# Index-score and attention-score products moved from plain fp32 matmuls to three fp32r passes over split high and low operands

A Trainium2 kernel in raw Bass, reviewed for correctness before it was run.

## The reference

~~~python
import math
import jax, jax.numpy as jnp
from jax import lax
import numpy as np
D_MODEL = 1024
BATCH = 1
SEQ = 512
DEPTH = 1
D_MIX = D_MODEL
M_HEADS = 4
M_DH = D_MODEL // 8
M_WIDTH = M_HEADS * M_DH
CONV_W = 4
CHUNK = 64
A_HEADS = 8
A_DH = D_MODEL // 16
A_WIDTH = A_HEADS * A_DH
IDX_HEADS = 8
IDX_DH = 64
TOPK_MAX = 256
Q_BLOCK = 128
P_HEADS = 8
N_KEYS = 128
N_EXPERTS = N_KEYS * N_KEYS
P_DK = 128
P_TOPK = 16
P_TOK_BLOCK = 128
EPS = 1e-6
_COL_SIZES = (M_WIDTH, M_WIDTH, M_WIDTH, M_WIDTH, M_HEADS, M_HEADS,
              A_WIDTH, A_DH, A_DH, IDX_HEADS * IDX_DH, IDX_DH, IDX_HEADS)
D_IN = 4 * M_WIDTH + 2 * M_HEADS + A_WIDTH + 2 * A_DH + IDX_HEADS * IDX_DH + IDX_DH + IDX_HEADS
F_GATE_OFFSET = 4 * M_WIDTH + M_HEADS
kernel_name = "hymba_mlstm_dsa_peer_block"
def _rmsnorm(x, g):
    xf = x.astype(jnp.float32)
    y = xf * lax.rsqrt(jnp.mean(xf * xf, axis=-1, keepdims=True) + EPS)
    return (y * g.astype(jnp.float32)).astype(x.dtype)
def _headnorm(h, g):
    B, T, H, d = h.shape
    return _rmsnorm(h, g.reshape(H, d)).reshape(B, T, H * d)
def _split_cols(z):
    parts, off = [], 0
    for n in _COL_SIZES:
        parts.append(z[..., off:off + n])
        off += n
    return parts
def _causal_conv(x, w):
    T = x.shape[1]
    xp = jnp.pad(x, ((0, 0), (CONV_W - 1, 0), (0, 0)))
    out = xp[:, 0:T] * w[0]
    for j in range(1, CONV_W):
        out = out + xp[:, j:j + T] * w[j]
    return out
def _mlstm(q, k, v, i_pre, f_pre):
    B, T, H, Dk = q.shape
    Dv = v.shape[-1]
    NC = T // CHUNK
    def to_chunks(a):
        a = a.astype(jnp.float32).reshape((B, NC, CHUNK, H) + a.shape[3:])
        return jnp.moveaxis(a, 3, 1)
    q = to_chunks(q) * (Dk ** -0.5)
    k = to_chunks(k)
    v = to_chunks(v)
    ig = to_chunks(i_pre)
    b = jnp.cumsum(jax.nn.log_sigmoid(to_chunks(f_pre)), -1)
    b_last = b[..., -1]
    causal = jnp.tril(jnp.ones((CHUNK, CHUNK), dtype=bool))
    log_d = jnp.where(causal, b[..., :, None] - b[..., None, :] + ig[..., None, :], -jnp.inf)
    a = b_last[..., None] - b + ig
    m_loc = jnp.max(a, axis=-1)
    w_loc = jnp.exp(a - m_loc[..., None])
    kv = jnp.einsum('bhcsd,bhcse->bhcde', k * w_loc[..., None], v)
    ks = jnp.einsum('bhcs,bhcsd->bhcd', w_loc, k)
    def step(carry, inp):
        C, n, m = carry
        bl, ml, kvc, ksc = inp
        m_new = jnp.maximum(bl + m, ml)
        dec = jnp.exp(bl + m - m_new)
        inj = jnp.exp(ml - m_new)
        C_new = dec[..., None, None] * C + inj[..., None, None] * kvc
        n_new = dec[..., None] * n + inj[..., None] * ksc
        return (C_new, n_new, m_new), (C, n, m)
    init = (jnp.zeros((B, H, Dk, Dv), jnp.float32),
            jnp.zeros((B, H, Dk), jnp.float32),
            jnp.zeros((B, H), jnp.float32))
    xs = (jnp.moveaxis(b_last, 2, 0), jnp.moveaxis(m_loc, 2, 0),
          jnp.moveaxis(kv, 2, 0), jnp.moveaxis(ks, 2, 0))
    _, (C0, n0, m0) = lax.scan(step, init, xs)
    C0 = jnp.moveaxis(C0, 0, 2)
    n0 = jnp.moveaxis(n0, 0, 2)
    m0 = jnp.moveaxis(m0, 0, 2)
    m_inter = b + m0[..., None]
    m_t = jnp.maximum(m_inter, jnp.max(log_d, axis=-1))
    w_inter = jnp.exp(m_inter - m_t)
    s = jnp.einsum('bhctd,bhcsd->bhcts', q, k) * jnp.exp(log_d - m_t[..., None])
    num = (jnp.einsum('bhcts,bhcse->bhcte', s, v)
           + w_inter[..., None] * jnp.einsum('bhctd,bhcde->bhcte', q, C0))
    den = jnp.sum(s, axis=-1) + w_inter * jnp.einsum('bhctd,bhcd->bhct', q, n0)
    h = num / jnp.maximum(jnp.abs(den), jnp.exp(-m_t))[..., None]
    return jnp.moveaxis(h, 1, 3).reshape(B, T, H, Dv)
def _dsa(q, k, v, qi, ki, wi):
    B, T, H, dh = q.shape
    n_sel = min(TOPK_MAX, T // 4)
    NB = T // Q_BLOCK
    idx_scale = (IDX_DH ** -0.5) * (IDX_HEADS ** -0.5)
    att_scale = dh ** -0.5
    key_pos = jnp.arange(T)
    def blocks(a):
        return jnp.moveaxis(a.reshape((B, NB, Q_BLOCK) + a.shape[2:]), 1, 0)
    def block(args):
        qb, qib, wib, tb = args
        rel = jax.nn.relu(jnp.einsum('bqhd,bsd->bqhs', qib, ki))
        score = jnp.einsum('bqhs,bqh->bqs', rel, wib).astype(jnp.float32) * idx_scale
        admissible = key_pos[None, :] <= tb[:, None]
        score = jnp.where(admissible[None], score, -jnp.inf)
        _, idx = lax.top_k(score, n_sel)
        kg = jax.vmap(lambda kk, ii: kk[ii])(k, idx)
        vg = jax.vmap(lambda vv, ii: vv[ii])(v, idx)
        s = jnp.einsum('bqhd,bqkd->bqhk', qb, kg).astype(jnp.float32) * att_scale
        ok = idx <= tb[None, :, None]
        s = jnp.where(ok[:, :, None, :], s, -jnp.inf)
        p = jax.nn.softmax(s, axis=-1).astype(vg.dtype)
        return jnp.einsum('bqhk,bqkd->bqhd', p, vg)
    out = lax.map(block, (blocks(q), blocks(qi), blocks(wi), key_pos.reshape(NB, Q_BLOCK)))
    return jnp.moveaxis(out, 0, 1).reshape(B, T, H, dh)
def _peer(h, w_q, sub_keys, u_tab, v_tab):
    B, T, D = h.shape
    n_tok = B * T
    xt = h.reshape(n_tok, D)
    qry = (xt @ w_q).reshape(n_tok, P_HEADS, 2, P_DK // 2)
    s = jnp.einsum('nhpd,hpkd->nhpk', qry, sub_keys).astype(jnp.float32)
    s1, i1 = lax.top_k(s[:, :, 0], P_TOPK)
    s2, i2 = lax.top_k(s[:, :, 1], P_TOPK)
    cand = (s1[..., :, None] + s2[..., None, :]).reshape(n_tok, P_HEADS, P_TOPK * P_TOPK)
    cidx = (i1[..., :, None] * N_KEYS + i2[..., None, :]).reshape(n_tok, P_HEADS, P_TOPK * P_TOPK)
    top, pos = lax.top_k(cand, P_TOPK)
    eidx = jnp.take_along_axis(cidx, pos, axis=-1).reshape(n_tok, P_HEADS * P_TOPK)
    gate = jax.nn.softmax(top, axis=-1).reshape(n_tok, P_HEADS * P_TOPK).astype(h.dtype)
    nb = n_tok // P_TOK_BLOCK
    def block(args):
        xb, eb, gb = args
        a = jnp.einsum('nd,nkd->nk', xb, u_tab[eb])
        return jnp.einsum('nk,nkd->nd', gb * jax.nn.gelu(a, approximate=False), v_tab[eb])
    out = lax.map(block, (xt.reshape(nb, P_TOK_BLOCK, D),
                          eidx.reshape(nb, P_TOK_BLOCK, P_HEADS * P_TOPK),
                          gate.reshape(nb, P_TOK_BLOCK, P_HEADS * P_TOPK)))
    return out.reshape(B, T, D)
def setup_inputs(seed: int = 0) -> dict:
    key = jax.random.key(seed)
    ks = jax.random.split(key, 20)
    f32 = jnp.float32
    D = D_MODEL
    nrm = lambda k, s: jax.random.normal(k, s, f32)
    x = nrm(ks[0], (BATCH, SEQ, D))
    c = nrm(ks[1], (BATCH, D))
    w_ada = nrm(ks[2], (DEPTH, D, 6 * D)) * (0.5 * D ** -0.5)
    b_ada = nrm(ks[3], (DEPTH, 6 * D)) * 0.02
    norm1_g = 1.0 + 0.02 * nrm(ks[4], (DEPTH, D))
    w_in = nrm(ks[5], (DEPTH, D, D_IN)) * D ** -0.5
    f_bias = jnp.linspace(3.0, 6.0, M_HEADS, dtype=f32)
    b_in = (0.02 * nrm(ks[6], (DEPTH, D_IN))).at[:, F_GATE_OFFSET:F_GATE_OFFSET + M_HEADS].add(f_bias)
    conv_qk = nrm(ks[7], (DEPTH, CONV_W, 2 * M_WIDTH)) * CONV_W ** -0.5
    out_norm_m = 1.0 + 0.02 * nrm(ks[8], (DEPTH, M_WIDTH))
    out_norm_a = 1.0 + 0.02 * nrm(ks[9], (DEPTH, A_WIDTH))
    w_out = nrm(ks[10], (DEPTH, D_MIX, D)) * D_MIX ** -0.5
    norm2_g = 1.0 + 0.02 * nrm(ks[11], (DEPTH, D))
    w_peer_q = nrm(ks[12], (DEPTH, D, P_HEADS * P_DK)) * D ** -0.5
    peer_sub_keys = nrm(ks[13], (DEPTH, P_HEADS, 2, N_KEYS, P_DK // 2)) * (P_DK // 2) ** -0.5
    peer_u = nrm(ks[14], (DEPTH, N_EXPERTS, D)) * D ** -0.5
    peer_v = nrm(ks[15], (DEPTH, N_EXPERTS, D)) * P_HEADS ** -0.5
    final_g = 1.0 + 0.02 * nrm(ks[16], (D,))
    return {"x": x, "c": c, "w_ada": w_ada, "b_ada": b_ada, "norm1_g": norm1_g,
            "w_in": w_in, "b_in": b_in, "conv_qk": conv_qk, "out_norm_m": out_norm_m,
            "out_norm_a": out_norm_a, "w_out": w_out, "norm2_g": norm2_g,
            "w_peer_q": w_peer_q, "peer_sub_keys": peer_sub_keys, "peer_u": peer_u,
            "peer_v": peer_v, "final_g": final_g}
def reference(x, c, w_ada, b_ada, norm1_g, w_in, b_in, conv_qk, out_norm_m, out_norm_a,
              w_out, norm2_g, w_peer_q, peer_sub_keys, peer_u, peer_v, final_g):
    B, T, _ = x.shape
    for l in range(DEPTH):
        ada = jax.nn.silu(c) @ w_ada[l] + b_ada[l]
        sh1, sc1, g1, sh2, sc2, g2 = jnp.split(ada, 6, axis=-1)
        h = _rmsnorm(x, norm1_g[l]) * (1.0 + sc1[:, None]) + sh1[:, None]
        z = h @ w_in[l] + b_in[l]
        mq, mk, mv, mo, mi, mf, aq, ak, av, iq, ik, iw = _split_cols(z)
        qk = jax.nn.silu(_causal_conv(jnp.concatenate([mq, mk], axis=-1), conv_qk[l]))
        mq, mk = qk[..., :M_WIDTH], qk[..., M_WIDTH:]
        hm = _mlstm(mq.reshape(B, T, M_HEADS, M_DH), mk.reshape(B, T, M_HEADS, M_DH),
                    mv.reshape(B, T, M_HEADS, M_DH), mi, mf)
        hm = _headnorm(hm, out_norm_m[l]).astype(x.dtype) * jax.nn.sigmoid(mo)
        ha = _dsa(aq.reshape(B, T, A_HEADS, A_DH), ak, av,
                  iq.reshape(B, T, IDX_HEADS, IDX_DH), ik, iw)
        ha = _headnorm(ha, out_norm_a[l]).astype(x.dtype)
        y = jnp.concatenate([hm, ha], axis=-1) @ w_out[l]
        x = x + g1[:, None] * y
        h2 = _rmsnorm(x, norm2_g[l]) * (1.0 + sc2[:, None]) + sh2[:, None]
        x = x + g2[:, None] * _peer(h2, w_peer_q[l], peer_sub_keys[l], peer_u[l], peer_v[l])
    return _rmsnorm(x, final_g)
_drawn_inputs = setup_inputs
def setup_inputs(seed=0):
    import zlib
    import numpy as np
    out = dict(_drawn_inputs(seed))
    spreads = {}
    factors = {'norm1_g': 4.634,
     'out_norm_m': 79.053,
     'out_norm_a': 49.317,
     'norm2_g': 25.204,
     'final_g': 26.175}
    for name, (base, spread) in spreads.items():
        noise = np.random.default_rng([zlib.crc32(name.encode()), seed]).standard_normal(out[name].shape)
        drawn = base * np.exp(spread * noise) if base else spread * noise
        out[name] = __import__('jax').numpy.asarray(drawn.astype(out[name].dtype))
    for name, factor in factors.items():
        out[name] = (out[name] * factor).astype(out[name].dtype)
    return out
~~~

## The kernel before

This version passed the check below.

Parts that the change does not touch are left out, as marked.

~~~python
import concourse.bass as bass
from concourse import mybir
from contextlib import ExitStack
D = 1024
T = 512
P = 128
KB = D // P
NT = T // P
CONV_W = 4
M_HEADS, M_DH = 4, 128
A_HEADS, A_DH = 8, 64
IDX_HEADS = 8
N_SEL = 128
P_HEADS, N_KEYS, P_TOPK = 8, 128, 16
EPS = 1e-6
Z_IQ, Z_IK, Z_MISC, Z_MQ, Z_MK, Z_AQ, Z_AK, Z_MV, Z_MO = 0, 4, 5, 6, 10, 14, 18, 19, 23
Z_TILES = 27
Z_HEAD = 6
ADA_HEAD, ADA_CHUNKS = 8, 24
ADA_DVE = 5
MISC_MI, MISC_IW, MISC_MF, MISC_AV = 0, 8, 32, 64
C_C, C_BADA, C_N1, C_BIN, C_CONV = 0, 8, 56, 64, 91
C_OUTN, C_N2, C_FG, C_END = 123, 131, 139, 147
GROUPS = 4
GI = N_KEYS // GROUPS
UNIT = 512
RAW_SLOTS, SPLIT_SLOTS = 4, 2
ZU, OU, QU, EU = 2 * Z_TILES, 2 * KB, 2 * KB, 2 * GI
UNITS = ZU + OU + QU + 2 * GROUPS * EU
GATE_SCALE = 2.0 ** 15
GT = 8
NEG, TAKEN = -1e30, -3e30
# ... lines 33 to 75 left out
def build_layer(nc, x_t, cols_in, wada_in, stream_in, keys_in, out):
    fp32, fp32r, u32, fp16 = mybir.dt.float32, mybir.dt.float32r, mybir.dt.uint32, mybir.dt.float16
    ALU, ACT, AX = mybir.AluOpType, mybir.ActivationFunctionType, mybir.AxisListType
    ds = bass.ds
    ORDER, FIRST = stream_order()
    x2_dram = nc.dram_tensor("x2_dram", [P, KB, T], fp32, kind="Internal").ap()
    part_dram = nc.dram_tensor("part_dram", [GROUPS - 1, KB, P, T], fp32, kind="Internal").ap()
    BASE = 16512
# ... lines 84 to 93 left out
    raw = at("raw", [P, RAW_SLOTS, UNIT], A0 + 32768)
    w_hi = at("w_hi", [P, SPLIT_SLOTS, UNIT], A0 + 40960, fp32r)
    w_lo = at("w_lo", [P, SPLIT_SLOTS, UNIT], A0 + 45056, fp32r)
    B0 = A0 + 49152
    c_hi = at("c_hi", [P, SPLIT_SLOTS, T], B0, fp32r)
    c_lo = at("c_lo", [P, SPLIT_SLOTS, T], B0 + 4096, fp32r)
# ... lines 100 to 116 left out
    def fa(name, shape, offset, dt=fp32):
        return at(name, shape, 4 * offset, dt)
    def fb(name, shape, offset, dt=fp32):
        return at(name, shape, B0 + 4 * offset, dt)
    x = fa("x", [P, KB, T], 0)
    z = fa("z", [P, Z_TILES, T], 4096)
    ada_w0 = fa("ada_w0", [P, ADA_HEAD, KB, 256], 16384)
    ada_acc0 = fa("ada_acc0", [P, ADA_HEAD, 256], 12800)
    ada_w = fa("ada_w", [P, 3, KB, 256], 17920)
    qk = fa("qk", [P, 2 * M_HEADS, T], 24064)
    mask = fa("mask", [P, 1280], 28160)
    score = fa("score", [P, 1152], 29440)
    relu = fa("relu", [P, 2, T], 30592)
    misc_t = fa("misc_t", [P, NT, P], 31616)
    emm = fa("emm", [P, NT, M_HEADS], 32128)
    wcol = fa("wcol", [P, NT, M_HEADS], 32144)
    den = fa("den", [P, NT, M_HEADS], 32160)
    hrs = fa("hrs", [P, NT, M_HEADS], 32176)
    ada_acc = fb("ada_acc", [P, 2, 256], 6200)
    best8 = fb("best8", [P, 3 * 8], 6144)
    s_max = fa("s_max", [P, 4], 32192)
    s_sum = fa("s_sum", [P, 4], 32200)
    s_neg = fa("s_neg", [P, 4], 32208)
    o_rs = fa("o_rs", [P, NT, A_HEADS], 32216)
    v_aug = fa("v_aug", [P, NT, M_HEADS, M_DH + 1], 4096 + T * Z_IQ)
    decay = [fa(f"decay{n}", [P, 1280], o) for n, o in enumerate((29440, 19984, 21264))]
    num = fa("num", [P, NT, M_HEADS, M_DH + 1], 17920)
    hm = fa("hm", [P, NT, M_HEADS, M_DH], 4096 + T * Z_MQ)
    hm2 = fa("hm2", [P, NT, M_HEADS, M_DH], 4096 + T * Z_MK)
    h_tmp = fa("h_tmp", [P, KB, T], 4096)
    rstd = fa("rstd", [P, T], 4096 + T * KB)
    sq = fa("sq", [P, KB, T], 4096 + T * (KB + 1))
    prob = fb("prob", [P, 3, T], 0)
    prob_t = fb("prob_t", [P, 2, NT, P], 1536)
    att = fa("att", [P, NT, A_HEADS, A_DH], 24064)
    att2 = fb("att2", [P, A_HEADS, A_DH], 2560)
    rows = fb("rows", [P, 5, T], 3072)
    R_LF, R_B, R_W, R_MX, R_M = range(5)
    sel = fb("sel", [P, M_HEADS, P], 5632)
    q_t = fa("q_t", [P, P_HEADS, T], 4096)
    s12 = fa("s12", [P, P_HEADS, NT, 2, N_KEYS], 16384)
    keys = fa("keys", [P, P_HEADS, 2 * N_KEYS], 24576)
    best = fa("best", [P, NT * P_HEADS, 2, P_TOPK], 26624)
    best_iu = fa("best_iu", [P, NT * P_HEADS, 2, P_TOPK], 27648, u32)
# ... lines 161 to 163 left out
    gsum = fa("gsum", [P, NT * P_HEADS], 30720)
    best_if = fb("best_if", [P, NT * P_HEADS, 2, P_TOPK], 0)
    pos_f = fb("pos_f", [P, 2, NT * P_HEADS, P_TOPK], 1024)
    pick = fa("pick", [P, P_HEADS, P_TOPK, P_TOPK], 16384)
    slot_t = fa("slot_t", [P, 3, NT * P_HEADS * P_TOPK], 18432)
# ... lines 169 to 172 left out
    bank = [nc.alloc_psum_tensor(f"bank{i}", [P, 512], fp32) for i in range(8)]
    ctx = ExitStack()
    with ctx:
        names = {}
        def S(name):
            if name not in names:
                names[name] = ctx.enter_context(nc.semaphore(name))
            return names[name]
        raw_ready = [S(f"raw_ready{i}") for i in range(RAW_SLOTS)]
        block = ctx.enter_context(nc.Block())
        tile_bank = bank[0:2]
        gate_bank = bank[2:4]
        sum_bank = bank[4:8]
        def ada_loads(c):
            return (c - ADA_HEAD) // 3 + 1
        ADA_BESIDE = list(range(1, 8)) + list(range(10, 16)) + [19, 23, Z_TILES - 1]
        HM_TR = (8, 9, 11, 12)
        ATT_TR = 2 * A_HEADS
        def att_bank(t):
            return bank[t % 2] if t < NT - 1 else bank[2]
        SILU_AFTER = {15: (0, 1), 16: (2, 3), 17: (4, 5), Z_TILES - 2: (6, 7)}
        POOL_ADA_TILES = (14, 18, 22)
        POOL_ADA = 30
        V_TR = Z_MV + 3
        TILE0 = {("z", 0): 0, ("o", 0): Z_TILES, ("q", 0): Z_TILES + KB}
        for g in range(GROUPS):
            TILE0["u", g] = Z_TILES + 2 * KB + g * GI
        @block.sync
        def _(sp):
            sp.wait_ge(S("x_in"), 16)
            for c in range(ADA_HEAD):
                sp.dma_start(ada_w0[:, c, :, :], wada_in[c]).then_inc(S(f"ada_head{c}"), 16)
            for n in range(RAW_SLOTS):
                sp.dma_start(raw[:, n, :], stream_in[n]).then_inc(raw_ready[n], 16)
            def refill(n, slot):
                sp.wait_ge(S("w_split"), n - (RAW_SLOTS - 1))
                src = stream_in[n] if isinstance(n, int) else stream_in[ds(n, 1), :, :].rearrange("a p f -> (a p) f")
                sp.dma_start(raw[:, slot, :], src).then_inc(raw_ready[slot], 16)
            def refills(first, end):
# ... lines 212 to 239 left out
            refills(at + 4 * KB, UNITS)
        def coef_lows(eng, own, subtract, g, other=None, halfway=(), beside=None, begun=None):
            first, buf = FIRST["v", g], (g % 2) * GI
            def clow(k, s, i1):
# ... lines 244 to 273 left out
        def _(pool):
            own = Steps(pool, S("pool_own"))
            own.do(pool.memset(ones[:, :], 1.0))
            own.do(pool.memset(ident[:, :], 0.0))
            own.do(pool.affine_select(out=ident[:, :], in_=ident[:, :], compare_op=ALU.not_equal, fill=1.0, base=0,
                                      pattern=[[-1, P]], channel_multiplier=1))
            own.do(pool.iota(iota[:, :], pattern=[[1, N_KEYS]], base=0, channel_multiplier=0,
                             allow_small_or_imprecise_dtypes=True))
            own.do(pool.iota(key_rep[:, :, :], pattern=[[1, N_KEYS], [0, GT]], base=0, channel_multiplier=0,
                             allow_small_or_imprecise_dtypes=True))
            own.do(pool.memset(sel[:, :, :], 0.0))
            own.do(pool.affine_select(out=sel[:, :, :], in_=sel[:, :, :], compare_op=ALU.not_equal, fill=-1.0, base=0,
                                      pattern=[[-1, M_HEADS], [0, P]], channel_multiplier=1))
            pool.sem_inc(S("consts"), 1)
            def norm_low(n):
                for k in range(KB // 2):
                    pool.wait_ge(S("h_high"), KB * n + k + 1)
                    pool.tensor_tensor(hs_lo[:, k, :], h_tmp[:, k, :], hs_hi[:, k, :].bitcast(fp32), ALU.subtract
                                       ).then_inc(S("h_low"), 1)
            def low(n, slot):
                pool.wait_ge(S("w_high"), n + 1)
                pool.tensor_tensor(w_lo[:, slot % SPLIT_SLOTS, :], raw[:, slot % RAW_SLOTS, :],
                                   w_hi[:, slot % SPLIT_SLOTS, :].bitcast(fp32), ALU.subtract).then_inc(S("w_split"), 1)
            def lows(first, count):
                with pool.Fori(0, count // 4) as i:
                    for u in range(4):
                        low(i * 4 + (first + u), first + u)
                for n in range(first + count // 4 * 4, first + count):
                    low(n, n)
            pool.wait_ge(S("rstd0"), 1)
            pool.wait_ge(S("x_in"), 16)
            for k in range(KB):
                own.did(pool.tensor_tensor(h_tmp[:, k, :], x[:, k, :], rstd[:, :], ALU.mult))
            own.settle()
            pool.sem_inc(S("x_scaled"), 1)
            low(0, 0)
            low(1, 1)
            norm_low(0)
            own.do(pool.memset(mask[:, 0:P], 0.0))
            pool.affine_select(out=mask[:, 0:P], in_=mask[:, 0:P], compare_op=ALU.is_ge, fill=NEG, base=0,
                               pattern=[[-1, P]], channel_multiplier=1).then_inc(S("mask0"), 1)
            lows(2, POOL_ADA - 2)
            for n in range(ZU + 2 - POOL_ADA):
                low(POOL_ADA + n, POOL_ADA + n)
                c, k = ADA_CHUNKS - 3 + n // KB, n % KB
                if c < ADA_CHUNKS:
                    w, acc = ada_w[:, c % 3, :, :], ada_acc[:, c % 2, :]
                    if k == 0:
                        continue
                    if k == 1:
                        pool.wait_ge(S("ada_scaled"), ADA_HEAD + c - (ADA_CHUNKS - 3) + 1)
                        pool.wait_ge(S("ada_used"), c - 1)
                    else:
                        own.settle()
                    ins = pool.tensor_tensor(acc, w[:, 0, :] if k == 1 else acc, w[:, k, :], ALU.add)
                    if k < KB - 1:
                        own.did(ins)
                    else:
                        ins.then_inc(S("ada_summed_pool"), 1)
            for h in range(M_HEADS):
                pool.wait_ge(S("decay_exp"), h + 1)
                off = 0
                for j in range(NT):
                    blk = decay[h % 3][:, off:off + P]
                    ins = pool.affine_select(out=blk, in_=blk, compare_op=ALU.is_ge, fill=0.0, base=0,
                                             pattern=[[1, P]], channel_multiplier=-1)
                    off += (NT - j) * P
                ins.then_inc(S("decay_cut"), 1)
            for k in range(KB):
                src = z[:, Z_MO + k, :] if k < 4 else z[:, Z_IQ + k - 4, :]
                pool.wait_ge(S("cat_high"), k + 1)
                pool.tensor_tensor(hs_lo[:, k, :], src, hs_hi[:, k, :].bitcast(fp32), ALU.subtract
                                   ).then_inc(S("cat_low"), 1)
            lows(ZU + 2, OU)
            norm_low(1)
            lows(ZU + OU + 2, QU + EU * 2)
            for g in range(GROUPS):
                first = FIRST["v", g]
                if g == GROUPS - 2:
                    coef_lows(pool, own, pool.tensor_tensor, g, low)
                elif g < GROUPS - 1:
                    lows(first + 2, EU)
                else:
                    lows(first + 2, EU - 4)
                    low(UNITS - 2, UNITS - 2)
                    low(UNITS - 1, UNITS - 1)
                if g + 2 < GROUPS:
                    lows(FIRST["u", g + 2] + 2, EU)
        @block.scalar
        def _(act):
            own = Steps(act, S("act_own"))
            A = act.activation
# ... lines 366 to 373 left out
            for k in range(KB):
                A(sq[:, k, :], x[:, k, :], ACT.Square).then_inc(S("x_sq"), 1)
            act.sem_inc(S("tile_out"), 2)
            def high_at(i, slot, free=True):
                if free:
                    act.wait_ge(S("unit_done"), i * 4 + (slot - 1) if i is not None else slot - 1)
                full = 16 * (slot // RAW_SLOTS + 1)
                act.wait_ge(raw_ready[slot % RAW_SLOTS], i * 16 + full if i is not None else full)
                A(w_hi[:, slot % SPLIT_SLOTS, :], raw[:, slot % RAW_SLOTS, :], ACT.Copy).then_inc(S("w_high"), 1)
            def root(n):
                act.wait_ge(S("mean_ready"), n + 1)
                A(rstd[:, :], rstd[:, :], ACT.Sqrt).then_inc(S("root_ready"), 1)
            def norm_high(n):
                for k in range(KB):
                    act.wait_ge(S("h_ready"), KB * n + k + 1)
                    A(hs_hi[:, k, :], h_tmp[:, k, :], ACT.Copy).then_inc(S("h_high"), 1)
            act.wait_ge(S("c_silu"), 1)
            for c in range(ADA_HEAD):
                act.wait_ge(S(f"ada_head{c}"), 16)
                for k in range(ADA_DVE, KB):
                    ins = A(ada_w0[:, c, k, :], ada_w0[:, c, k, :], ACT.Copy, scale=silu_c[:, k:k + 1])
                ins.then_inc(S("ada_scaled"), 1)
                if c == 2:
                    root(0)
            high_at(None, 0, False)
            high_at(None, 1, False)
            norm_high(0)
            def z_out(t, bankno):
                act.wait_ge(S("unit_done"), t * 2 + 2)
                dst = z[:, t, :] if isinstance(t, int) else z[:, ds(t, 1), :]
                b = cols[:, C_BIN + t:C_BIN + t + 1] if isinstance(t, int) else cols[:, ds(t + C_BIN, 1)]
                A(dst, tile_bank[bankno][:, :], ACT.Identity, bias=b).then_inc(S("tile_out"), 1)
            act.wait_ge(S("h_low"), KB // 2)
            act.wait_ge(S("h_low_late"), KB // 2)
            for c in range(ADA_HEAD, ADA_HEAD + 3):
                ada_load(c)
            idx_tiles = [t for t in range(1, NT) for h in range(IDX_HEADS)]
            for t in range(Z_TILES):
                high_at(None, 2 * t + 2)
                high_at(None, 2 * t + 3)
                z_out(t, t % 2)
                if t == Z_HEAD:
                    act.wait_ge(S("misc_tr"), 1)
                    A(misc_t[:, :, :], bank[3][:, :].rearrange("p (t c) -> p t c", t=NT), ACT.Copy
                      ).then_inc(S("misc_ready"), 1)
                for n in range(4 * (t - Z_HEAD - 1), 4 * (t - Z_HEAD)):
                    if 0 <= n < len(idx_tiles):
                        w = (idx_tiles[n] + 1) * P
                        act.wait_ge(S("idx_dot"), n + 1)
                        if n >= 2:
                            act.wait_ge(S("idx_added"), n - 1)
                        A(relu[:, n % 2, 0:w], bank[4 + n % 4][:, 0:w], ACT.Relu).then_inc(S("idx_relu"), 1)
                if t in ADA_BESIDE[:-3]:
                    ada_load(ADA_HEAD + 3 + ADA_BESIDE.index(t))
                if t in POOL_ADA_TILES:
                    c = ADA_CHUNKS - 3 + POOL_ADA_TILES.index(t)
                    act.wait_ge(S(f"ada_in{c % 3}"), 16 * ada_loads(c))
                    for k in range(KB):
                        ins = A(ada_w[:, c % 3, k, :], ada_w[:, c % 3, k, :], ACT.Copy, scale=silu_c[:, k:k + 1])
                    ins.then_inc(S("ada_scaled"), 1)
                if t == Z_HEAD + 1:
# ... lines 435 to 438 left out
                for c in SILU_AFTER.get(t, ()):
                    act.wait_ge(S("conv"), c + 1)
                    A(qk[:, c, :], qk[:, c, :], ACT.Silu).then_inc(S("qk_ready"), 1)
                h = t - V_TR
                if 0 <= h < M_HEADS:
                    act.wait_ge(S("v_tr"), h + 1)
                    A(v_aug[:, :, h, 0:M_DH], bank[4 + h][:, :].rearrange("p (j d) -> p j d", j=NT),
                      ACT.Copy).then_inc(S("v_ready"), 1)
            act.wait_ge(S("tile_out"), Z_TILES + 2)
            act.wait_ge(S("col_tr"), 1)
            A(wcol[:, :, :], bank[3][:, 0:NT * M_HEADS].rearrange("p (j h) -> p j h", j=NT), ACT.Copy
              ).then_inc(S("wcol_ready"), 1)
            act.wait_ge(S("wcol_ready"), 1)
            A(emm[:, :, :], bank[3][:, 16:16 + NT * M_HEADS].rearrange("p (j h) -> p j h", j=NT), ACT.Exp,
              scale=-1.0).then_inc(S("emm_ready"), 1)
            for h in range(M_HEADS):
                act.wait_ge(S("decay_arg"), h + 1)
                A(decay[h % 3][:, :], decay[h % 3][:, :], ACT.Exp).then_inc(S("decay_exp"), 1)
            heads = NT * A_HEADS
            def att_root(t):
                act.wait_ge(S("att_mean"), t + 1)
                A(o_rs[:, t, :], o_rs[:, t, :], ACT.Sqrt).then_inc(S("att_root"), 1)
            def cat_high(k):
                src = z[:, Z_MO + k, :] if k < 4 else z[:, Z_IQ + k - 4, :]
                A(hs_hi[:, k, :], src, ACT.Copy).then_inc(S("cat_high"), 1)
            for n in range(heads + 1):
                if n < heads:
                    act.wait_ge(S("s_masked"), n + 1)
                    w = (n // A_HEADS + 1) * P
                    A(prob[:, n % 3, 0:w], prob[:, n % 3, 0:w], ACT.Exp, bias=s_neg[:, n % 4:n % 4 + 1],
                      scale=A_DH ** -0.5, accum_out=s_sum[:, n % 4:n % 4 + 1]).then_inc(S("p_ready"), 1)
                m = n - 1
                if m >= 0:
                    tiles_of = m // A_HEADS + 1
                    act.wait_ge(S("p_tr"), m + 1)
                    if m >= 2:
                        act.wait_ge(S("o_dot"), m - 1)
                    A(prob_t[:, m % 2, 0:tiles_of, :], bank[6 + m % 2][:, 0:tiles_of * P].rearrange(
                        "p (s q) -> p s q", q=P), ACT.Copy).then_inc(S("pt_ready"), 1)
                if n == 2:
                    for h in range(M_HEADS):
# ... lines 480 to 494 left out
            def highs(first, count):
                with act.Fori(0, count // 4) as i:
                    for u in range(4):
                        high_at(i, first + u)
            highs(ZU + 2, OU)
            for k in range(KB):
                act.wait_ge(S("tile_out"), TILE0["o", 0] + k + 3)
                A(sq[:, k, :], x[:, k, :], ACT.Square).then_inc(S("x_sq"), 1)
            act.dma_start(x2_dram, x[:, :, :]).then_inc(S("x2_saved"), 16)
            root(1)
            norm_high(1)
            def scores_out(k):
                act.wait_ge(S("keys_dot"), k + 1)
                A(s12[:, k // 2, 2 * (k % 2):2 * (k % 2) + 2, :, :], bank[4 + k % 4][:, :].rearrange(
                    "p (t a e) -> p t a e", t=2, a=2), ACT.Copy).then_inc(S("s_ready"), 1)
            act.wait_ge(S("h_low"), KB)
            act.wait_ge(S("h_low_late"), KB)
            for h in range(P_HEADS):
                u = FIRST["q", 0] + 2 * h + 2
                high_at(None, u)
                high_at(None, u + 1)
                act.wait_ge(S("unit_done"), u)
                A(q_t[:, h, :], tile_bank[(TILE0["q", 0] + h) % 2][:, :], ACT.Copy).then_inc(S("tile_out"), 1)
                if h:
                    scores_out(2 * h - 2)
# ... lines 520 to 522 left out
            def u_tile(g, i, j, early=None):
# ... lines 524 to 527 left out
                high_at(i, u + 1)
                act.wait_ge(S("unit_done"), i * 4 + u)
                tile_no = i * 2 + ((g % 2) * GI + j)
                dst = coef[:, tile_no, :] if isinstance(i, int) else coef[:, ds(tile_no, 1), :]
                A(dst, tile_bank[(TILE0["u", g] + j) % 2][:, :], ACT.Gelu).then_inc(S("tile_out"), 1)
            def u_tiles(g):
                with act.Fori(0, GI // 2 - 1) as i:
                    for j in range(2):
                        u_tile(g, i, j)
            def chigh(g, slot, i1):
                src = coef[:, i1, :] if isinstance(i1, int) else coef[:, ds(i1, 1), :]
                A(c_hi[:, slot % SPLIT_SLOTS, :], src, ACT.Copy).then_inc(S(f"c_high{g}"), 1)
            def first_chighs(g, which=(0, 1)):
                act.wait_ge(S("gated"), (g + 1) * T // GT + 2)
                for k in which:
                    chigh(g, FIRST["v", g] + k, (g % 2) * GI + k)
            def v_units(g):
# ... lines 545 to 547 left out
                for half in range(2):
# ... lines 549 to 553 left out
                    for u in range(4):
# ... lines 555 to 559 left out
                        if k < GI or half == 0:
                            if f + k >= UNITS:
                                act.wait_ge(S("unit_done"), f + k - 1)
                            chigh(g, f + k, buf + k % GI)
            def gelu_table():
# ... lines 565 to 600 left out
        def _(dve):
            own = Steps(dve, S("dve_own"))
            rnd = Rounds(dve, S("dve_round"))
            V = nc.vector
# ... lines 605 to 657 left out
            def conv_tile(c):
                dve.wait_ge(S("tile_out"), Z_MQ + c + 3)
                src, dst = z[:, Z_MQ + c, :], qk[:, c, :]
                tap = lambda j: cols[:, C_CONV + 4 * c + j:C_CONV + 4 * c + j + 1]
# ... lines 662 to 694 left out
            R = lambda k: rows[0:4, k, :]
# ... lines 696 to 724 left out
            own.do(V.tensor_scalar(ada[:, 40:48], ada[:, 40:48], 1.0 / GATE_SCALE, None, ALU.mult))
            dve.wait_ge(S("idx_dot"), len(spans) * IDX_HEADS)
            V.memset(v_aug[:, :, :, M_DH:M_DH + 1], 1.0).then_inc(S("v_ones"), 1)
            def decay_arg(h):
# ... lines 729 to 815 left out
            for n in range(heads + 3):
                if n < heads:
                    t = n // A_HEADS
                    w, at_mask = (t + 1) * P, t * (t + 1) // 2 * P
                    dve.wait_ge(S("s_dot"), n + 1)
                    if n >= 3:
                        dve.wait_ge(S("p_tr"), n - 2)
# ... lines 823 to 849 left out
            for k in range(KB):
                dve.wait_ge(S("unit_done"), FIRST["o", 0] + 2 * k + 2)
                V.scalar_tensor_tensor(out=x[:, k, :], in0=tile_bank[(TILE0["o", 0] + k) % 2][:, :],
                                       scalar=ada[:, 16 + k:17 + k], in1=x[:, k, :], op0=ALU.mult, op1=ALU.add
                                       ).then_inc(S("tile_out"), 1)
            dve.wait_ge(S("tile_out"), TILE0["o", 0] + KB + 2)
            mean(1, bank[3])
            own.did(V.tensor_tensor(h_tmp[:, 0, :], x[:, 0, :], rstd[:, :], ALU.mult))
# ... lines 858 to 863 left out
            H = P_HEADS
# ... lines 865 to 911 left out
            for t in range(NT):
                sl = slice(t * P_HEADS, (t + 1) * P_HEADS)
                V.tensor_tensor(top[:, sl, :], top[:, sl, :], gsum[:, sl].unsqueeze(2).broadcast_to([P, P_HEADS, 16]),
                                ALU.subtract).then_inc(S("top_shift"), 1)
                for a in range(2):
                    ranks = iota[:, 0:16].unsqueeze(1).unsqueeze(1).broadcast_to([P, P_HEADS, 16, 16])
# ... lines 918 to 957 left out
            def gate_group(g, between=None):
                if g in (0, GROUPS - 1):
                    for q in range(2):
                        one_hots(g, q, q)
                dve.wait_ge(S("tile_out"), TILE0["u", g] + GI + 2)
                pairs = T // GT // 2
                for start, end in ((1, pairs // 2 + 1), (pairs // 2 + 1, pairs)):
# ... lines 965 to 972 left out
            def sums_out(g, half, ds_=range(4)):
                for d in ds_:
# ... lines 975 to 977 left out
                    else:
                        dve.wait_ge(S("unit_done"), FIRST["v", g] + (half + 1) * GI)
                    if g < GROUPS - 1:
                        if g or half:
# ... lines 982 to 1028 left out
        def _(pe):
# ... lines 1030 to 1035 left out
            def ada_chunk(c):
# ... lines 1037 to 1044 left out
                for j in range(2):
                    for n, part_sum in enumerate(parts):
                        ins = mm(bank[2][:, 2 * c + j:2 * c + j + 1], part_sum[:, j * P:(j + 1) * P], ones[:, 0:1],
                                 start=(n == 0), stop=(n == len(parts) - 1))
                ins.then_inc(S("ada_used"), 1)
            def split_unit(u, out_of, start, stop, inputs=None):
                s = u % SPLIT_SLOTS
                half = 4 * (not start)
                for k in range(4):
                    if inputs:
                        inputs(half + k)
                    wh = w_hi[:, s, k * P:(k + 1) * P]
                    mm(out_of, wh, hs_hi[:, half + k, :], start=(start and k == 0), stop=False)
                    mm(out_of, wh, hs_lo[:, half + k, :], start=False, stop=False)
                    ins = mm(out_of, w_lo[:, s, k * P:(k + 1) * P], hs_hi[:, half + k, :], start=False,
                             stop=(stop and k == 3))
                return ins
            def tile(phase, i, j, extra=None, inputs=None):
                u0, t0 = FIRST[phase] + 2 * j, TILE0[phase] + j
                dst = tile_bank[t0 % 2][:, :]
                pe.wait_ge(S("tile_out"), i * 2 + (t0 + 1))
                for h in range(2):
                    pe.wait_ge(S("w_split"), i * 4 + (u0 + h + 1))
                    split_unit(u0 + h, dst, h == 0, h == 1, inputs).then_inc(S("unit_done"), 1)
                    if extra:
                        extra(i, 2 * j + h)
            def tiles(phase, count, extra=None, inputs=None):
                if inputs:
                    for j in range(2):
                        tile(phase, 0, j, extra, inputs if j == 0 else None)
                with pe.Fori(1 if inputs else 0, count // 2) as i:
                    for j in range(2):
                        tile(phase, i, j, extra)
            def normed_input(n):
                half = KB // 2
                return lambda k: pe.wait_ge(S("h_low" if k < half else "h_low_late"), n * half + k % half + 1)
            def transposes(dst, sources):
                for n, src in enumerate(sources):
                    w = src.shape[0]
                    ins = nc.tensor.transpose(dst[:, n * w:(n + 1) * w], src, ident[0:w, 0:w])
                return ins
            pe.wait_ge(S("consts"), 1)
            square_sums(0)
            for c in range(ADA_HEAD):
                ada_chunk(c)
            idx = [(t, h) for t in range(1, NT) for h in range(IDX_HEADS)]
            def index_product(n):
                t, h = idx[n]
                if n >= 4:
                    pe.wait_ge(S("idx_relu"), n - 3)
                r = slice(64 * (h % 2), 64 * (h % 2) + 64)
                mm(bank[4 + n % 4][:, 0:(t + 1) * P], z[r, Z_IQ + h // 2, t * P:(t + 1) * P],
                   z[r, Z_IK, 0:(t + 1) * P], start=True, stop=True).then_inc(S("idx_dot"), 1)
            def beside(i, unit):
                u = unit - 2 * Z_HEAD
                if u == 1:
                    pe.wait_ge(S("tile_out"), Z_HEAD + 2)
                    transposes(bank[3], [z[:, Z_MISC, t * P:(t + 1) * P] for t in range(NT)]).then_inc(S("misc_tr"), 1)
                for n in (2 * u - 4, 2 * u - 3):
                    if 0 <= n < len(idx):
                        index_product(n)
                if unit % 2 and unit // 2 in ADA_BESIDE:
                    ada_chunk(ADA_HEAD + ADA_BESIDE.index(unit // 2))
                h = unit // 2 - V_TR
                if unit % 2 and 0 <= h < M_HEADS:
                    pe.wait_ge(S("idx_relu"), len(idx))
                    pe.wait_ge(S("tile_out"), Z_MV + h + 3)
                    transposes(bank[4 + h], [z[:, Z_MV + h, t * P:(t + 1) * P] for t in range(NT)]
                               ).then_inc(S("v_tr"), 1)
            for t in range(Z_TILES):
                tile(("z", 0), 0, t, beside, normed_input(0) if t == 0 else None)
            pe.wait_ge(S("v_ready"), M_HEADS)
            pe.wait_ge(S("rows_ready"), 1)
            pe.wait_ge(S("misc_ready"), 1)
            for k, row in enumerate((R_W, R_M)):
                for j in range(NT):
                    c = 16 * k + 4 * j
# ... lines 1122 to 1128 left out
            def neg_m(h):
                if h >= 2:
                    pe.wait_ge(S("decay_arg"), h - 1)
                mm(bank[2 + h % 2][:, :], sel[0:4, h, :], rows[0:4, R_MX, :], start=True, stop=True
                   ).then_inc(S("neg_m"), 1)
            def key_products(h):
                for j in range(NT):
                    n = h * NT + j
                    if n >= 2:
                        pe.wait_ge(S("decayed"), n - 1)
                    mm(bank[4 + n % 2][:, 0:(NT - j) * P], qk[:, M_HEADS + h, j * P:(j + 1) * P], qk[:, h, j * P:T],
                       start=True, stop=True).then_inc(S("qk_dot"), 1)
            def value_products(h):
                pe.wait_ge(S("decayed"), (h + 1) * NT)
                for i in range(NT):
# ... lines 1144 to 1147 left out
                    for j in range(i + 1):
                        a = off + (i - j) * P
                        ins = mm(bank[6 + i // 2][:, c:c + M_DH + 1], decay[h % 3][:, a:a + P], v_aug[:, j, h, :],
                                 start=(j == 0), stop=(j == i))
                        off += (NT - j) * P
# ... lines 1153 to 1160 left out
                           ).then_inc(S("att_tr"), 1)
            neg_m(0)
            for h in range(M_HEADS):
                if h + 1 < M_HEADS:
                    neg_m(h + 1)
                key_products(h)
                if h:
                    value_products(h - 1)
            value_products(M_HEADS - 1)
            heads = NT * A_HEADS
            pe.wait_ge(S("decayed"), M_HEADS * NT)
            pe.wait_ge(S("num_out"), 2 * M_HEADS)
            for n in range(heads + 2):
                if n < heads:
                    t, h = divmod(n, A_HEADS)
                    if n >= 2:
                        pe.wait_ge(S("s_masked"), n - 1)
                    r = slice(64 * (h % 2), 64 * (h % 2) + 64)
                    mm(bank[4 + n % 2][:, 0:(t + 1) * P], z[r, Z_AQ + h // 2, t * P:(t + 1) * P],
                       z[r, Z_AK, 0:(t + 1) * P], start=True, stop=True).then_inc(S("s_dot"), 1)
                m = n - 1
                if 0 <= m < heads:
                    pe.wait_ge(S("p_ready"), m + 1)
                    if m >= 2:
                        pe.wait_ge(S("pt_ready"), m - 1)
                    transposes(bank[6 + m % 2], [prob[:, m % 3, s * P:(s + 1) * P] for s in range(m // A_HEADS + 1)]
                               ).then_inc(S("p_tr"), 1)
                m = n - 2
                if 0 <= m < heads:
                    t = m // A_HEADS
                    pe.wait_ge(S("pt_ready"), m + 1)
                    if m >= 2:
                        pe.wait_ge(S("o_out"), m - 1)
                    for s in range(t + 1):
                        ins = mm(bank[2 + m % 2][:, 0:A_DH], prob_t[:, m % 2, s, :],
                                 misc_t[:, s, MISC_AV:MISC_AV + A_DH], start=(s == 0), stop=(s == t))
                    ins.then_inc(S("o_dot"), 1)
                if n in HM_TR:
# ... lines 1199 to 1208 left out
            def key_scores(i, unit):
                h, pair = divmod(unit - 2, 2)
                if h < 0:
                    return
                k = 2 * h + pair
                pe.wait_ge(S("tile_out"), TILE0["q", 0] + h + 3)
                pe.wait_ge(S("keys_in"), 16)
                if k >= 4:
                    pe.wait_ge(S("s_ready"), k - 3)
                for a in range(2):
                    t = 2 * pair + a
                    ins = mm(bank[4 + k % 4][:, a * 256:(a + 1) * 256], q_t[:, h, t * P:(t + 1) * P], keys[:, h, :],
                             start=True, stop=True)
                ins.then_inc(S("keys_dot"), 1)
            for h in range(P_HEADS):
# ... lines 1224 to 1235 left out
            def v_units(g, with_gates):
# ... lines 1237 to 1239 left out
                for half in range(2):
                    f = first + half * GI
                    def unit(i, u, start, stop):
# ... lines 1243 to 1245 left out
                        for d in range(4):
# ... lines 1247 to 1256 left out
                            if stop and d < 3:
                                ins.then_inc(S("sum_done"), 1)
                        ins.then_inc(S("unit_done"), 1)
                        q = half * GI + u + 1
                        last = isinstance(i, int) and i * 4 + q == EU
# ... lines 1262 to 1299 left out
_INS = ["x_t", "cols", "wada", "stream", "keys"]
# ... lines 1301 to 1353 left out
def kernel(**inputs):
# ... lines 1355 to 1360 left out
    for name in _INS:
        arr = np.ascontiguousarray(laid[name])
        arrays[f"in_{name}"] = arr
        args.append(nc.dram_tensor(f"in_{name}", arr.shape, mybir.dt.float32, kind="ExternalInput").ap())
    out = nc.dram_tensor("out_t", [P, KB, T], mybir.dt.float32, kind="ExternalOutput").ap()
# ... lines 1366 to 1369 left out
~~~

## The change

The indexer products and the attention logits were plain fp32 matmuls over the projected `z` tiles. The change splits those query and key tiles into an fp32r high part, made by ScalarE, and an fp32r low part, made by GpSimd. TensorE then forms each product as high·high + high·low + low·high, as the projections already do. The low parts replace their `z` tiles in place, and the high parts use space that is idle at the time: the later softmax buffers, and slots of `hs_hi`/`hs_lo` that the mixer's output does not need until attention has ended.

~~~diff
--- before.py
+++ after.py
@@ -138,8 +138,13 @@
     s_sum = fa("s_sum", [P, 4], 32200)
     s_neg = fa("s_neg", [P, 4], 32208)
     o_rs = fa("o_rs", [P, NT, A_HEADS], 32216)
     v_aug = fa("v_aug", [P, NT, M_HEADS, M_DH + 1], 4096 + T * Z_IQ)
+    i_hi = fb("i_hi", [P, 5, T], 0, fp32r)
+    i_lo = fa("i_lo", [P, 5, T], 4096 + T * Z_IQ, fp32r)
+    aq_hi = at("aq_hi", [P, 4, T], A0 + 16384 + 4 * T * 4, fp32r)
+    ak_hi = at("ak_hi", [P, T], A0 + 4 * T * 7, fp32r)
+    a_lo = fa("a_lo", [P, 5, T], 4096 + T * Z_AQ, fp32r)
     decay = [fa(f"decay{n}", [P, 1280], o) for n, o in enumerate((29440, 19984, 21264))]
     num = fa("num", [P, NT, M_HEADS, M_DH + 1], 17920)
     hm = fa("hm", [P, NT, M_HEADS, M_DH], 4096 + T * Z_MQ)
     hm2 = fa("hm2", [P, NT, M_HEADS, M_DH], 4096 + T * Z_MK)
@@ -189,8 +194,11 @@
         HM_TR = (8, 9, 11, 12)
         ATT_TR = 2 * A_HEADS
         def att_bank(t):
             return bank[t % 2] if t < NT - 1 else bank[2]
+        A_SPLIT = ((0, 1), (2, 3), (4,), ())
+        def a_high(k):
+            return aq_hi[:, k, :] if k < 4 else ak_hi[:, :]
         SILU_AFTER = {15: (0, 1), 16: (2, 3), 17: (4, 5), Z_TILES - 2: (6, 7)}
         POOL_ADA_TILES = (14, 18, 22)
         POOL_ADA = 30
         V_TR = Z_MV + 3
@@ -311,9 +319,15 @@
             norm_low(0)
             own.do(pool.memset(mask[:, 0:P], 0.0))
             pool.affine_select(out=mask[:, 0:P], in_=mask[:, 0:P], compare_op=ALU.is_ge, fill=NEG, base=0,
                                pattern=[[-1, P]], channel_multiplier=1).then_inc(S("mask0"), 1)
-            lows(2, POOL_ADA - 2)
+            for t in range(5):
+                low(2 * t + 2, 2 * t + 2)
+                low(2 * t + 3, 2 * t + 3)
+                pool.wait_ge(S("i_high"), t + 1)
+                pool.tensor_tensor(i_lo[:, t, :], z[:, Z_IQ + t, :], i_hi[:, t, :].bitcast(fp32), ALU.subtract
+                                   ).then_inc(S("i_low"), 1)
+            lows(12, POOL_ADA - 12)
             for n in range(ZU + 2 - POOL_ADA):
                 low(POOL_ADA + n, POOL_ADA + n)
                 c, k = ADA_CHUNKS - 3 + n // KB, n % KB
                 if c < ADA_CHUNKS:
@@ -338,8 +352,12 @@
                     ins = pool.affine_select(out=blk, in_=blk, compare_op=ALU.is_ge, fill=0.0, base=0,
                                              pattern=[[1, P]], channel_multiplier=-1)
                     off += (NT - j) * P
                 ins.then_inc(S("decay_cut"), 1)
+                for k in A_SPLIT[h]:
+                    pool.wait_ge(S("a_high"), k + 1)
+                    pool.tensor_tensor(a_lo[:, k, :], z[:, Z_AQ + k, :], a_high(k).bitcast(fp32), ALU.subtract
+                                       ).then_inc(S("a_low"), 1)
             for k in range(KB):
                 src = z[:, Z_MO + k, :] if k < 4 else z[:, Z_IQ + k - 4, :]
                 pool.wait_ge(S("cat_high"), k + 1)
                 pool.tensor_tensor(hs_lo[:, k, :], src, hs_hi[:, k, :].bitcast(fp32), ALU.subtract
@@ -411,8 +429,11 @@
             for t in range(Z_TILES):
                 high_at(None, 2 * t + 2)
                 high_at(None, 2 * t + 3)
                 z_out(t, t % 2)
+                if t < 5:
+                    act.wait_ge(S("tile_out"), t + 3)
+                    A(i_hi[:, t, :], z[:, Z_IQ + t, :], ACT.Copy).then_inc(S("i_high"), 1)
                 if t == Z_HEAD:
                     act.wait_ge(S("misc_tr"), 1)
                     A(misc_t[:, :, :], bank[3][:, :].rearrange("p (t c) -> p t c", t=NT), ACT.Copy
                       ).then_inc(S("misc_ready"), 1)
@@ -453,8 +474,11 @@
               scale=-1.0).then_inc(S("emm_ready"), 1)
             for h in range(M_HEADS):
                 act.wait_ge(S("decay_arg"), h + 1)
                 A(decay[h % 3][:, :], decay[h % 3][:, :], ACT.Exp).then_inc(S("decay_exp"), 1)
+                for k in A_SPLIT[h]:
+                    act.wait_ge(S("unit_done"), ZU)
+                    A(a_high(k), z[:, Z_AQ + k, :], ACT.Copy).then_inc(S("a_high"), 1)
             heads = NT * A_HEADS
             def att_root(t):
                 act.wait_ge(S("att_mean"), t + 1)
                 A(o_rs[:, t, :], o_rs[:, t, :], ACT.Sqrt).then_inc(S("att_root"), 1)
@@ -1077,8 +1101,12 @@
                         tile(phase, i, j, extra)
             def normed_input(n):
                 half = KB // 2
                 return lambda k: pe.wait_ge(S("h_low" if k < half else "h_low_late"), n * half + k % half + 1)
+            def three_passes(dst, q_hi, q_lo, k_hi, k_lo):
+                for n, (a, b) in enumerate(((q_hi, k_hi), (q_hi, k_lo), (q_lo, k_hi))):
+                    ins = mm(dst, a, b, start=(n == 0), stop=(n == 2))
+                return ins
             def transposes(dst, sources):
                 for n, src in enumerate(sources):
                     w = src.shape[0]
                     ins = nc.tensor.transpose(dst[:, n * w:(n + 1) * w], src, ident[0:w, 0:w])
@@ -1092,10 +1120,13 @@
                 t, h = idx[n]
                 if n >= 4:
                     pe.wait_ge(S("idx_relu"), n - 3)
                 r = slice(64 * (h % 2), 64 * (h % 2) + 64)
-                mm(bank[4 + n % 4][:, 0:(t + 1) * P], z[r, Z_IQ + h // 2, t * P:(t + 1) * P],
-                   z[r, Z_IK, 0:(t + 1) * P], start=True, stop=True).then_inc(S("idx_dot"), 1)
+                if n == 0:
+                    pe.wait_ge(S("i_low"), 5)
+                q, k = slice(t * P, (t + 1) * P), slice(0, (t + 1) * P)
+                three_passes(bank[4 + n % 4][:, k], i_hi[r, h // 2, q], i_lo[r, h // 2, q], i_hi[r, 4, k], i_lo[r, 4, k]
+                             ).then_inc(S("idx_dot"), 1)
             def beside(i, unit):
                 u = unit - 2 * Z_HEAD
                 if u == 1:
                     pe.wait_ge(S("tile_out"), Z_HEAD + 2)
@@ -1175,10 +1206,13 @@
                     t, h = divmod(n, A_HEADS)
                     if n >= 2:
                         pe.wait_ge(S("s_masked"), n - 1)
                     r = slice(64 * (h % 2), 64 * (h % 2) + 64)
-                    mm(bank[4 + n % 2][:, 0:(t + 1) * P], z[r, Z_AQ + h // 2, t * P:(t + 1) * P],
-                       z[r, Z_AK, 0:(t + 1) * P], start=True, stop=True).then_inc(S("s_dot"), 1)
+                    if n == 0:
+                        pe.wait_ge(S("a_low"), 5)
+                    q, k = slice(t * P, (t + 1) * P), slice(0, (t + 1) * P)
+                    three_passes(bank[4 + n % 2][:, k], aq_hi[r, h // 2, q], a_lo[r, h // 2, q], ak_hi[r, k],
+                                 a_lo[r, 4, k]).then_inc(S("s_dot"), 1)
                 m = n - 1
                 if 0 <= m < heads:
                     pe.wait_ge(S("p_ready"), m + 1)
                     if m >= 2:
~~~

## The check

The check is the build for the chip, then a run in the instruction-level simulator with its race detector on. The run must end, and the outputs must be finite and agree with the reference within bounds. The ways it can end:

A. it passes
B. a data race: two accesses to the same memory (SBUF, PSUM or DRAM) that nothing orders, a PSUM bank conflict among them
C. a semaphore race: a wait that different increments can meet, or an increment or clear that is not ordered with a wait and can change what the wait sees
D. deadlock or hang: instructions wait on each other for ever, whether the build finds the cycle, the simulator stops, or the run times out
E. NaN or inf turns up in an output or on the way
F. wrong values: finite, but they differ from the reference by more than the check allows
G. a read of memory that was never written or still holds another tile's data, or an access out of bounds
H. the build refuses the kernel: no space, an operand or instruction that the hardware rules do not allow, or a check of the builder such as low-precision accumulation
I. the chip stops the program with an error

## The review, before the run

**Index split, space.** `i_hi` covers B0 floats 0..2560, exactly `prob` (0..1536) plus `prob_t` (1536..2560). `att2` starts at 2560 and `rows` at 3072, so neither is touched. `prob` is first written after `s_dot`, and `prob_t` after `p_tr`. PE issues both after its last index product, so those writes are ordered.

`i_lo` lies on `z` tiles 0..4. `v_aug` reuses them, but DVE waits for all of `idx_dot` before its ones. PE waits for all of `idx_relu` before the `v` transposes that ACT copies in.

**Index split, order.**
- ACT writes `z[:, t]`, waits `tile_out >= t + 3` (two initial counts plus t+1), then writes `i_hi`.
- Pool waits `i_high >= t + 1` and subtracts in place with identical offsets.
- PE waits `i_low >= 5` at product 0, in unit 14.
- `h_tmp` shares tiles 0..7, but ACT has already waited on `h_low` and `h_low_late` before the first `z_out`.

**Pool in step with ACT: deadlock?** Before blocking on `i_high` t+1, Pool has done `low` through 2t+3. ACT's `z_out(t)` needs `unit_done` 2t+2, hence `w_split` 2t+2, which is already given. The next `high_at(2t+4)` needs `unit_done` 2t+3, whose low parts are also done. The visible code shows no new cycle.

**Unit count.** The new loop covers 2..11. `lows(12, 18)` runs four trips of four (12..27), then the remainder 28 and 29. `POOL_ADA` = 30 continues from there. Since each trip advances by 4, and 4 mod 4 and 4 mod 2 are both 0, the raw and split slots agree.

**Attention split, space.** With two 16 KiB buffers below `raw`, `aq_hi` is slots 4..7 of the second and `ak_hi` is slot 7 of the first. ACT waits `unit_done >= ZU` (54), so every projection read has ended. During attention, `cat_high` and `cat_low` for k < 4 touch only slots 0..3. For k ≥ 4 the source is the transposed attention output of all four token tiles, which depends on the last `s_dot`. Pool's later low writes follow through `cat_high`. `a_lo` covers tiles 14..18, clear of `hm` (6..9), `hm2` (10..13) and `num` (past 27).

**Attention split, counts.** `A_SPLIT` gives 2+2+1+0 = 5 copies and 5 subtractions. ACT signals `decay_exp` before the copies, and Pool signals `decay_cut` before waiting on them. PE already waits for all sixteen `decayed`, so `a_low >= 5` adds no cycle.

**PSUM.** `three_passes` starts on the first matmul, stops on the third and returns the third for the increment. `idx_dot` and `s_dot` still rise once per product. Bank reuse is still guarded by `idx_relu` n-3 and `s_masked` n-1. No other accumulation group is open in banks 4..7 during index products, or in 4..5 during attention products. The Trainium skill's PSUM page says a starting matmul clears written-bits only in its own bank and quadrants, so the half-finished `tile_bank` sums survive.

**Shapes and dtypes.** Partition slices and widths match the old operands. High and low tensors are written with fp32r outputs, and the high ones are read back through `.bitcast(fp32)`, as for `w_hi` and `hs_hi`. Every byte read has been written.

**Numerics.** The dropped low·low term is second order, and the projections feeding these products already drop the same term. The selection of 128 keys and the later expert top-k are discontinuous, so a near tie could flip. The added error should be comparable with the error already in `z`.

**Least trusted place.** The visible code now issues fp32r matmuls on 64 partitions, half of them starting at partition 64, with widths down to 128. The visible fp32r matmuls before it contract 128 partitions. The Trainium skill's PSUM page records only that float32r forces the full column group, which M = 128 satisfies; nothing shown forbids a 64-row group. Second is the left-out layout: a hidden early tensor in B0 floats 0..2560, or another user of the borrowed slots, would race. Use of the same bytes by `prob` and the concat operands argues against it.

A 87%, B 4%, C 1%, D 1%, E 0.5%, F 3%, G 0.5%, H 2.5%, I 0.5%

Forecast: A

## The result

The version passed the check.

## Which parts matter

Each of these was run through the same check:

- the change without its part at lines 415 to 457 (from `if t == Z_HEAD:`) of the kernel before: deadlocked ("DeadlockException: Deadlock detected! / simulate(): machine quiescent with 60 timeline(s) still parked — deadlock: /   core 0 I-11680: parked on SemWait { wait: SyncWait { sync_type: semaphore, id: 113, ant_name: Some("w_split"), wait_mode: sem_ge_reg, wait_value: None, wait_reg: Some("SP_tmp_154") }, receive_overhead_ns: 0 }")
- the change without its part at lines 1096 to 1180 (from `mm(bank[4 + n % 4][:, 0:(t + 1) * P], z[r, Z_IQ + h // 2, t * P:(t + 1`) of the kernel before: read memory that it had not written, or went out of bounds ("RuntimeError: Attempt to read data for sbuf tensor z_74 (id: 31) accessed memory that's potentially conflicting with /   - i_lo_95 (line 89, ")

## Why

**Low parts written over `z`.** ACT writes a `z` tile and waits `act.wait_ge(S("tile_out"), t + 3)` before it copies that tile to `i_hi`. Pool waits `pool.wait_ge(S("i_high"), t + 1)` and only then subtracts in place. ACT has therefore read the old value before Pool overwrites it. PE waits `pe.wait_ge(S("i_low"), 5)`, which implies the high parts too, because each subtraction waited for its copy. Had Pool waited on `tile_out` instead, it could have destroyed a tile that ACT was still reading (not run).

Once the low parts sit there, the old operands are no longer valid. The run that left out the PE parts shows this. With the plain products back, the simulator stopped at a read of `z_74` whose memory was "potentially conflicting with" `i_lo_95`. That run also lost the new PE waits, so it does not show what the waits alone do.

**Pool now depends on ACT inside the projection.** In Pool's code order `low(0)` to `low(3)` come first, then the wait for `i_high >= 1`. In ACT's order the first copy follows `z_out(0)`, which needs two finished units, and Pool has already split those. In the full version nothing waits backwards: before each wait for `i_high >= t + 1`, Pool has split units up to 2t+3, while `z_out(t)` needs only 2t+2 units done.

The run without the ACT copies shows the other side. No instruction then raises `i_high`, so Pool stops with `w_split` at 4. By the visible waits, PE then waits for a fifth split, and ACT waits in `high_at(None, 6)` for `unit_done >= 5`. The tool printed an engine parked on `w_split`, through a register. The register name `SP_tmp_154` and the wait in `refill` point to the sync engine. The same run lost the `a_high` copies, but the `i_high` wait comes first in Pool's order.

**Unit count.** The loop splits units 2 to 11, and `lows(12, POOL_ADA - 12)` continues to 29. Keeping `lows(2, POOL_ADA - 2)` beside it would have split ten units twice and pushed `w_split` too high (not run).

**PE's new waits.** Product 0 is issued beside unit 14, after PE has seen `w_split >= 15`. Pool issues all five index subtractions before `low(12)`, so that wait cannot close a cycle. `A_SPLIT` names five tiles, which matches `a_low >= 5`. PE reaches that wait after all `decayed` increments and `num_out`. ACT raises `decay_exp`, and Pool raises `decay_cut`, before the copies and subtractions of that step. With only four tiles named, PE would have waited for ever (not run).

**Borrowed space.** The `aq_hi` and `ak_hi` bytes must not be read by the projection any more. `z_out(26)` already waits for `unit_done` 54, so the added wait for `ZU` repeats a fact that ACT has seen. `i_hi` ends at B0 float 2560, and `att2` starts there.

**PSUM.** `three_passes` starts on its first matmul only and returns the last one for the increment. On a chip, restarting on each pass would have kept only the last product (not run).

**Not settled.** No run removes a single wait. Lines 84 to 93 are left out, so that `aq_hi` and `ak_hi` lie in slots of `hs_hi` and `hs_lo` rests on the description of the change, not on printed offsets. The pass shows that the values stay within bounds, not the margin, and no run shows a change in speed.

## On a chip

A simulator pass leaves open how closely the chip's fp32r rounding and its three-pass sums on 64 partitions match the simulated values; nothing shown settles this. Even and odd heads use different row halves of the array, and the Trainium skill's PSUM page says that writes from different row tiles into one bank and quadrant can collide. In the code, neighbouring heads write different banks, and products that share a bank use the same row half.

## The review in hindsight

The forecast was right. The deciding step was "Pool in step with ACT": it compared what Pool has split before each `i_high` wait with what `z_out(t)` needs. The run without the ACT copies deadlocked on `w_split`, so that link does carry the program. The review also followed the in-place low parts to their new readers, and the second run confirmed that the old readers could not stay.

Two arguments held but left something out. "ACT waits `unit_done >= ZU` (54), so every projection read has ended" is true, but `z_out(26)` had already waited for the same value, so the quoted line adds no order that ACT did not already have.

The review also called B0 floats 0..2560 "exactly `prob` (0..1536) plus `prob_t`". `c_hi`, `c_lo`, `best_if` and `pos_f` are visibly declared in those bytes as well. By their names and the visible use of `c_hi` they serve the expert phase, after the index products, so the conclusion stands, but they needed a line.

The place it trusted least, fp32r on 64 partitions, caused no failure in the check.

## What to carry to other kernels

When a derived value is written over its source, list every later reader of the source and move each to the new operands; a plain read left behind was refused here as memory belonging to another tensor. When an engine that feeds a pipeline gains a wait on another engine, count how far the pipeline can run without passing that wait. Here the missing increments stopped the whole program, and the visible report named a semaphore further down the chain instead of the one that was never raised.
